# A change to a kernel

A Trainium2 kernel in raw Bass. Each change is traced through the code before it is run; then its result is given, and at the end why.

## The inputs

From the reference program:

~~~python
D_MODEL = 1024
BATCH = 1
SEQ = 256
DEPTH = 2
HEAD_DIM = 64
Q_BLOCK = 128
ROPE_THETA = 10000.0
NORM_EPS = 1e-6
NEG_INF = -1e30
MACARON_WEIGHT = 0.5
FFN_DIM = 2816
MEM_LEN = 256
XA_HEADS = 4
XA_HEAD_DIM = D_MODEL // XA_HEADS
MLA_HEADS = 4
MLA_Q_LORA = 192
MLA_KV_LORA = 128
MLA_NOPE_DIM = 64
MLA_ROPE_DIM = 32
MLA_V_DIM = 64
NSA_HEADS = 4
NSA_CMP_LEN = 32
NSA_CMP_STRIDE = 16
NSA_CMP_HIDDEN = 256
NSA_SEL_LEN = 64
NSA_SEL_BLOCKS = 8
NSA_SEL_Q_BLOCK = 64
NSA_WINDOW = 256
NSA_FORCE_SCORE = 1e4
FOX_HEADS = 4
S5_WIDTH = 256
S5_GROUP = 16
S5_GROUPS = S5_WIDTH // S5_GROUP
S5_STATE = 64
S5_DT_MIN = 1e-3
S5_DT_MAX = 1e-1
N_MIXERS = 4
GROUP_WIDTH = 256
MIX_WIDTH = N_MIXERS * GROUP_WIDTH
MLA_IN = MLA_Q_LORA + MLA_KV_LORA + MLA_ROPE_DIM
NSA_IN = NSA_HEADS * HEAD_DIM + 6 * HEAD_DIM + 3 * NSA_HEADS
FOX_IN = 3 * FOX_HEADS * HEAD_DIM + FOX_HEADS
S5_IN = S5_WIDTH
IN_WIDTH = MLA_IN + NSA_IN + FOX_IN + S5_IN
~~~

The reference program's inputs, by name, type and shape:

~~~text
x: float32 [1, 256, 1024]
mem: float32 [1, 256, 1024]
ffn1_pre_g: float32 [2, 1024]
ffn1_w_gate: float32 [2, 1024, 2816]
ffn1_w_up: float32 [2, 1024, 2816]
ffn1_w_down: float32 [2, 2816, 1024]
ffn1_post_g: float32 [2, 1024]
mix_pre_g: float32 [2, 1024]
mix_w_in: float32 [2, 1024, 2032]
mla_q_norm_g: float32 [2, 192]
mla_w_uq: float32 [2, 192, 384]
mla_kv_norm_g: float32 [2, 128]
mla_w_ukv: float32 [2, 128, 512]
nsa_cmp_pos: float32 [2, 2, 32, 64]
nsa_phi_w1: float32 [2, 2, 2048, 256]
nsa_phi_b1: float32 [2, 2, 256]
nsa_phi_w2: float32 [2, 2, 256, 64]
nsa_gate_b: float32 [2, 12]
fox_f_b: float32 [2, 4]
s5_lambda_re: float32 [2, 16, 64]
s5_lambda_im: float32 [2, 16, 64]
s5_log_dt: float32 [2, 16]
s5_b_re: float32 [2, 16, 64, 16]
s5_b_im: float32 [2, 16, 64, 16]
s5_c_re: float32 [2, 16, 16, 64]
s5_c_im: float32 [2, 16, 16, 64]
s5_d: float32 [2, 16, 16]
s5_glu_w: float32 [2, 256, 256]
s5_glu_b: float32 [2, 256]
mix_group_g: float32 [2, 4, 256]
mix_w_out: float32 [2, 1024, 1024]
mix_post_g: float32 [2, 1024]
xa_pre_g: float32 [2, 1024]
xa_mem_g: float32 [2, 1024]
xa_w_q: float32 [2, 1024, 1024]
xa_w_kv: float32 [2, 1024, 2048]
xa_w_o: float32 [2, 1024, 1024]
xa_post_g: float32 [2, 1024]
ffn2_pre_g: float32 [2, 1024]
ffn2_w_gate: float32 [2, 1024, 2816]
ffn2_w_up: float32 [2, 1024, 2816]
ffn2_w_down: float32 [2, 2816, 1024]
ffn2_post_g: float32 [2, 1024]
~~~

## The kernel

This version passes the check below. Parts that the changes do not touch are left out, as marked.

~~~python
from contextlib import ExitStack
import numpy as np
import concourse.bass as bass
from concourse import mybir
F32 = mybir.dt.float32
F32R = mybir.dt.float32r
ALU = mybir.AluOpType
ACT = mybir.ActivationFunctionType
AX = mybir.AxisListType
DEPTH, S, D, F = 2, 256, 1024, 2816
P = 128
TT = S // P
KT = D // P
UC = 256
UNIT = KT * UC
FU = F // UC
# ... lines 17 to 22 left out
G5, C5, ST5 = 16, 16, 64
PAIRS = G5 // 2
C2 = 2 * C5
CH = 4
NCH = S // CH
# ... lines 28 to 30 left out
I_CQ, I_CKV, I_KPE, I_NQ = 0, 192, 320, 352
I_KC, I_VC, I_KSL, I_VSL, I_KW, I_VW, I_G = 608, 672, 736, 800, 864, 928, 992
I_FQ, I_FK, I_FV, I_FF, I_S5, I_END = 1004, 1260, 1516, 1772, 1776, 2032
# ... lines 34 to 41 stand in the diff
M_O = M_Q + 4
N_MID = M_O + 4
SLOTS = 3
N_UNITS = 2 * 3 * FU + N_MID
FFN_AT = (0, 3 * FU + N_MID)
def slot_of(u, l):
    return (u + l * N_UNITS) % SLOTS, u // SLOTS, sum(v - 3 * FU not in PHI_UNITS for v in range(u % SLOTS, u, SLOTS))
SLOT_USES = [len(range(s, N_UNITS, SLOTS)) for s in range(SLOTS)]
SPLITS = [sum(v - 3 * FU not in PHI_UNITS for v in range(s, N_UNITS, SLOTS)) for s in range(SLOTS)]
_at = 0
def _cols(n):
    global _at
    _at += n
    return _at - n
C_FFN1, C_MIX, C_XA, C_MEM, C_FFN2, C_GRP = (_cols(KT) for _ in range(6))
C_GLUB, C_PHIB, C_QN, C_KVN = _cols(2), _cols(4), _cols(2), _cols(1)
C_LR, C_LI, C_LDT = (_cols(PAIRS) for _ in range(3))
C_POS, C_GB, C_FB = _cols(2 * CMP_KT), _cols(3 * H), _cols(H)
# ... lines 60 to 66 stand in the diff
K_CNEG, K_C01 = _cols(TT * NC_CMP), _cols(TT * NC_CMP)
K_NCC, K_NSS, K_MCC, K_MSS = _cols(TT * HD), _cols(TT * HD), _cols(TT * MLA_R), _cols(TT * MLA_R)
K_MJ, K_MQ, K_HALF, K_FOLD = _cols(CH + 1), _cols(NCH), _cols(3), _cols(NC_CMP)
# ... lines 70 to 97 left out
def program(nc, x, memory, weights, cols, mats, post, consts, out, mem_scratch):
    ctx = ExitStack()
    with ctx:
# ... lines 101 to 113 left out
        pmat = sb("pmat", NMAT)
# ... lines 115 to 124 left out
        zone = sb("zone", 8192)
        rope_t = sb("rope_t", 1024)
        st = sb("st", 160)
        small = sb("small", 576)
        PS = ctx.enter_context(nc.psum_tensor("PS", [P, 8 * 512], F32))
        def bank(b, n=1):
            return PS[:, b * 512:(b + n) * 512]
        def v3(ap_, how_, **kw):
            return ap_.rearrange(how_, **kw)
        ident = con[:, K_ID:K_ID + P]
# ... lines 135 to 161 left out
        s_b4 = [v3(zone[:, i * 1024:(i + 1) * 1024], "p (g n) -> p g n", g=PAIRS) for i in range(2)]
        s_t0 = v3(zone[:, 2048:3072], "p (g r c) -> p g r c", g=PAIRS, r=CH)
        s_cs = [v3(zone[:, 3072 + i * 512:3584 + i * 512], "p (g q) -> p g q", g=PAIRS) for i in range(2)]
        s_c = [v3(zone[:, 4096 + i * 1280:5376 + i * 1280], "p (g j c) -> p g j c", g=PAIRS, j=CH + 1)
# ... lines 166 to 218 left out
        sem, growth = {}, {}
# ... lines 220 to 228 left out
        unit_done = [signal(f"unit_done{s}", SLOT_USES[s]) for s in range(SLOTS)]
        for name, n in dict(
# ... lines 231 to 233 left out
                gu_half=2 * FU, tanh_done=4 * FU, gate_out=4 * FU, hid_done=4 * FU, hid_t=2 * FU, hid_hi_done=2 * FU, hid_split=2 * FU,
                dt_done=1, expo_ready=1, ang_ready=1, trig_done=1, s5_c_done=1, s5_w_done=1,
                proj_done=9, proj_half=4, s5_us=1, s5_u_dve=1, s5_t=1, s5_lb_act=1, s5_lb_dve=1, s5_k=1, s5_kd=1,
# ... lines 237 to 271 left out
            def at(self, name, n):
                return sem[name], self.l * growth[name] + n + CREDIT.get(name, 0)
# ... lines 274 to 283 left out
        def ffn_unit(l, f, role, i=0):
            du, i0 = dict(first=(0, 0), second=(1, 0), a=(2, 1), b=(3, 1), down=(4, 0), last=(3 * FU - 1, 0))[role]
            s, n, ns = slot_of(FFN_AT[f] + du, l)
            return s, i + (n - i0), i + (ns - i0)
        FILL = [0, 16, 32, 40, 48, 56, 60]
# ... lines 289 to 302 left out
        def y_done(l, q):
            s, n, _ = (ffn_unit(l, 0, "last"), mid(l, M_OUT + 3), mid(l, M_O + 3), ffn_unit(l, 1, "last"))[q]
            return unit_done[s], n + 1
# ... lines 306 to 313 left out
            return vn[:, g - 1, t] if g in (1, 2) else (vm if g == 0 else vf)[:, t, hh]
        s1 = v3(bank(2, 2), "p (h s) -> p h s", h=H)
# ... lines 316 to 322 stand in the diff
        hid_f = hid_hi[:, :].bitcast(F32)
        w_f = [w[:, :].bitcast(F32) for w in w_hi]
        block = ctx.enter_context(nc.Block())
        @block.sync
        def _(sp):
# ... lines 328 to 330 left out
            for l in range(DEPTH):
                E = Engine(sp, "sp", l)
                def load(s, unit):
                    sp.dma_start(raw[s][:, :], weights[l * N_UNITS + unit]).then_inc(sem[raw_in[s]], 16)
                def ffn_loads(f):
# ... lines 336 to 339 left out
                    if l == 0 and f == 0:
                        quarter, half = UNIT // 4, UNIT // 2
                        sp.dma_start(raw[0][:, 0:quarter], weights[0][:, 0:quarter]).then_inc(s_first, 16)
                        sp.dma_start(raw[0][:, quarter:half], weights[0][:, quarter:half]).then_inc(s_second, 16)
                        sp.dma_start(raw[0][:, half:], weights[0][:, half:]).then_inc(sem[raw_in[0]], 16)
                        sp.dma_start(raw[1][:, 0:half], weights[1][:, 0:half]).then_inc(s_third, 16)
                        sp.dma_start(raw[1][:, half:], weights[1][:, half:]).then_inc(sem[raw_in[1]], 16)
# ... lines 347 to 358 left out
                for m in range(N_MID):
                    s, n, ns = mid(l, m)
                    if m - SLOTS in PHI_UNITS:
                        sp.wait_ge(*E.at(unit_done[s], n))
# ... lines 363 to 369 left out
                    sp.wait_ge(sem["h_done"], DEPTH * growth["h_done"] + CREDIT["h_done"] - 2 + t + q)
# ... lines 371 to 373 left out
        def _(pool):
# ... lines 375 to 383 left out
            half = con[:, K_HALF:K_HALF + 1]
# ... lines 385 to 412 left out
                def tt(o, a, b, op):
                    E.step(g.tensor_tensor(o, a, b, op))
# ... lines 415 to 536 left out
        def _(act):
            a = nc.scalar
            for l in range(DEPTH):
                E, N = Engine(act, "act", l), Engine(act, "act", l + 1)
                def split(s, n, ns):
                    act.wait_ge(*E.at(unit_done[s], n))
                    act.wait_ge(*E.at(raw_in[s], n * 16 + 16))
                    for c_ in (slice(0, UNIT // 2), slice(UNIT // 2, UNIT)):
                        a.activation(w_hi[s][:, c_], raw[s][:, c_], ACT.Copy).then_inc(sem[hi_done[s]], 1)
                def next_split(s):
                    act.wait_ge(*N.at(unit_done[s], 0))
                    act.wait_ge(*N.at(raw_in[s], 16))
                    for c_ in (slice(0, UNIT // 2), slice(UNIT // 2, UNIT)):
                        a.activation(w_hi[s][:, c_], raw[s][:, c_], ACT.Copy).then_inc(sem[hi_done[s]], 1)
                def split_mid(m):
                    split(*mid(l, m))
# ... lines 553 to 572 left out
                def fill_hi(p):
                    n, fi, gc = PRE[p]
                    for k in range(KT):
                        act.wait_ge(*E.at("xt_ready", XT_AT[p] + k + 1))
                        a.activation(xh3[:, k], row_tile(k), ACT.Copy, scale=pcol[:, gc + k:gc + k + 1]).then_inc(sem["x_hi_done"], 1)
                def fill_hi_of(p, t, ks):
                    n, fi, gc = PRE[p]
                    for k in ks:
                        act.wait_ge(*E.at("xt_ready", XT_AT[p] + KT * t + k + 1))
                        a.activation(xh3[:, k, t * P:(t + 1) * P], tok_tile(t, k), ACT.Copy,
                                     scale=pcol[:, gc + k:gc + k + 1]).then_inc(sem["x_hi_done"], 1)
                def tanh_of(f, i, t):
                    n = PRE[3 * f][0]
                    if t == 0:
                        act.wait_ge(*E.at("gu_half", i + (f * FU + 1)))
                    else:
                        s, n_, _ = ffn_unit(l, f, "second") if isinstance(i, int) and i == 0 else ffn_unit(l, f, "b", i)
                        act.wait_ge(*E.at(unit_done[s], n_ + 1))
# ... lines 591 to 594 left out
                def hid_to_hi(f, i, to):
                    act.wait_ge(*E.at("hid_t", i + (f * FU + 1)))
                    a.activation(to, bank(6), ACT.Copy).then_inc(sem["hid_hi_done"], 1)
                def ffn_piece(f, i, last):
# ... lines 599 to 601 left out
                    if l == 0 and f == 0 and isinstance(i, int) and i == 1:
                        act.wait_ge(b_t, 1)
                        a.activation(zone[:, 0:2048], PS[:, 0:4 * 512], ACT.Copy).then_inc(b_tc, 1)
                        act.wait_ge(b_tc, 1)
                        act.dma_start(mem_scratch, zone[:, 0:2048]).then_inc(s_memst, 16)
                    split(*ffn_unit(l, f, "last") if last else ffn_unit(l, f, "a", i + 1))
                    tanh_of(f, i, 1)
                    if not last:
                        split(*ffn_unit(l, f, "b", i + 1))
# ... lines 611 to 619 stand in the diff
                        tanh_of(f, 0, 1)
                        act.wait_ge(s_mem, 16)
# ... lines 622 to 624 left out
                    else:
                        split(*ffn_unit(l, f, "a", 1))
# ... lines 627 to 634 stand in the diff
                    hid_to_hi(f, FU - 1, x_hi[:, 0:2 * S])
                def load_gain(n):
# ... lines 637 to 639 left out
                if l == 0:
                    act.wait_ge(s_con0, 16)
                    a.activation(st[:, 0:1], ident[:, 0:1], ACT.Copy)
                    act.wait_ge(x_in[0], 32)
                    fill_hi_of(0, 0, range(1))
                    for q in range(4):
                        act.wait_ge(*((s_first, 16), (s_second, 16), E.at(raw_in[0], 16), E.at(raw_in[0], 16))[q])
                        c_ = slice(q * UNIT // 4, (q + 1) * UNIT // 4)
                        a.activation(w_hi[0][:, c_], raw[0][:, c_], ACT.Copy).then_inc(sem[hi_done[0]], 1)
                        fill_hi_of(0, 0, range(q + 1, q + 2))
                    fill_hi_of(0, 0, range(5, 6))
                    for q in range(2):
                        act.wait_ge(*((s_third, 16) if q < 1 else E.at(raw_in[1], 16)))
                        c_ = slice(q * UNIT // 2, (q + 1) * UNIT // 2)
                        a.activation(w_hi[1][:, c_], raw[1][:, c_], ACT.Copy).then_inc(sem[hi_done[1]], 1)
                    fill_hi_of(0, 0, range(6, KT))
                    h_square(0, 0)
                    a.activation(dt_, pcol[:, C_LDT:C_LDT + PAIRS], ACT.Exp).then_inc(sem["dt_done"], 1)
                else:
                    fill_hi_of(0, 0, range(6))
                    h_square(0, 0)
                    a.activation(dt_, pcol[:, C_LDT:C_LDT + PAIRS], ACT.Exp).then_inc(sem["dt_done"], 1)
                    fill_hi_of(0, 0, range(6, KT))
                ffn_first(0)
                if l == 0:
                    act.dma_start(pmat[:, :], mats[0]).then_inc(s_pmat, 16)
# ... lines 666 to 670 left out
                a.activation(magj, laj, ACT.Exp)
                act.wait_ge(*E.at("ang_ready", 1))
                E.step(a.activation(proj[:, 0:552], nsa_q[:, 0:552], ACT.Abs))
                quarter = con[:, K_HALF + 2:K_HALF + 3]
                a.activation(snj, nsa_q[:, 0:40], ACT.Sin)
# ... lines 676 to 681 stand in the diff
                ffn_piece(0, FU - 1, True)
                ffn_tail(0)
# ... lines 684 to 686 left out
                fill_hi_of(1, 0, range(6))
                h_square(1, 0)
                fill_hi_of(1, 0, (6, 7))
                fill_hi_of(1, 1, range(6))
                def evac(g, t):
                    if t == 0:
                        act.wait_ge(*E.at("proj_half", g + 1))
                    else:
                        s, n, _ = mid(l, 2 * g + 1 if g else 0)
                        act.wait_ge(*E.at(unit_done[s], n + 1))
                    if g == 0:
                        act.wait_ge(*E.at("rstd_done", RSTD[N_PM] + t + 1))
                    r_, at = rstd[N_PM][:, t:t + 1], 0
                    for lo, hi in IN_GROUPS[g]:
                        src = bank(t if g else (4, 1)[t])[:, at:at + hi - lo]
                        at += hi - lo
                        if lo == I_FF:
                            to = flog[:, t]
                        elif lo == I_FV:
                            to, src = vf[:, t, :, 0:HD], v3(src, "p (h d) -> p h d", h=H)
                        else:
                            to = pr3[:, t, lo:hi]
                        i = a.activation(to, src, ACT.Copy, scale=r_)
                    i.then_inc(sem["proj_done"], 1)
                evac(0, 0)
                fill_hi_of(1, 1, (6, 7))
                h_square(1, 1)
                load_gain(1)
                split_mid(2)
                act.wait_ge(*E.at("s5_us", 1))
# ... lines 717 to 739 stand in the diff
                evac(1, 1)
                act.wait_ge(*E.at("proj_done", 5))
# ... lines 742 to 748 left out
                evac(2, 0)
# ... lines 750 to 753 left out
                a.activation(ckv_t, bank(7)[:, 0:S], ACT.Copy, scale=pcol[:, C_KVN:C_KVN + 1]).then_inc(sem["mla_t1c"], 1)
# ... lines 755 to 761 left out
                a.activation(vm[:, :, :, 0:HD], kvp[:, :, :, HD:2 * HD], ACT.Copy).then_inc(sem["mla_nope"], 1)
# ... lines 763 to 765 left out
                a.activation(s_tmp[0], bank(4), ACT.Copy).then_inc(sem["s5_yc"], 1)
                act.wait_ge(s_memst, 16)
                act.dma_start(zone[:, 2048:4096], mem_scratch).then_inc(sem["mem_in"], 16)
                act.wait_ge(*E.at("s5_ga", 1))
                a.activation(s_tmp[2], s_tmp[1], ACT.Tanh, scale=GELU_S).then_inc(sem["s5_th"], 1)
                evac(3, 0)
                act.wait_ge(*E.at("mla_t2", 1))
                a.activation(qk_a[0:MLA_D, 0:H * S], bank(2, 2)[0:MLA_D], ACT.Copy).then_inc(sem["mla_qt"], 1)
# ... lines 774 to 782 left out
                def attention_t(g):
                    act.wait_ge(*E.at("att_t", POS[g] + 1))
                    a.activation(probs_t[:, 0:1024], bank(5, 2), ACT.Copy).then_inc(sem["att_tc_act"], 1)
                def evac_kv(q):
                    s, n, _ = mid(l, KV_UNITS[q])
                    act.wait_ge(*E.at(unit_done[s], n + 1))
                    if q == 4:
                        act.wait_ge(*E.at("x_split", FILL[FI_MEM] + KT))
# ... lines 791 to 804 left out
                def mixer_hi(ks):
                    for k in ks:
                        a.activation(xh3[:, k], group_tile(k), ACT.Copy, scale=pcol[:, C_GRP + k:C_GRP + k + 1]).then_inc(sem["x_hi_done"], 1)
# ... lines 808 to 810 left out
                                     scale=pcol[:, C_MEM + k:C_MEM + k + 1]).then_inc(sem["x_hi_done"], 1)
# ... lines 812 to 820 left out
                for half in range(2):
                    s, n, _ = mid(l, N_IN - 2 + half)
                    act.wait_ge(*E.at(unit_done[s], n + 1))
# ... lines 824 to 827 left out
                for i_ in range(2):
                    i = a.activation(s_tmp[1][:, i_ * S:(i_ + 1) * S], bank(5)[:, i_ * S:(i_ + 1) * S], ACT.Tanh,
                                     scale=0.5, bias=half_b[:, i_:i_ + 1])
                i.then_inc(sem["s5_zt"], 1)
                act.wait_ge(*E.at("gate_x", 1))
                a.activation(gates, gates, ACT.Tanh, scale=0.5).then_inc(sem["gate_th"], 1)
                attention(0)
                act.wait_ge(*E.at("fox_x", 1))
                a.activation(f_b2, f_a, ACT.Exp).then_inc(sem["fox_e"], 1)
                act.wait_ge(*E.at("fox_e", 1))
                a.activation(f_a, f_b2, ACT.Ln, bias=1.0).then_inc(sem["fox_ln"], 1)
                split_mid(10)
                evac_kv(0)
# ... lines 841 to 846 stand in the diff
                                     scale=-1.0 / SCALE[3])
                i.then_inc(sem["fox_nc"], 1)
                evac_kv(2)
                act.wait_ge(*E.at("fox_tq", 1))
                a.activation(qk_a[0:HD, 0:H * S], bank(6, 2)[0:HD], ACT.Copy).then_inc(sem["fox_qt"], 1)
                split_mid(14)
                evac_kv(3)
                attention(3)
# ... lines 855 to 867 stand in the diff
                act.wait_ge(*E.at("s5_out", 1))
                for k in range(2):
                    a.activation(s5_tiles[0][:, k], s_out[:, k], ACT.Copy).then_inc(sem["x_hi_done"], 1)
                split_mid(21)
                act.wait_ge(*E.at("phi_x", 1))
                a.activation(v3(hx2, "p (a n) -> p a n", n=NC_CMP), v3(hx2, "p (a n) -> p a n", n=NC_CMP),
                                 ACT.Tanh, scale=GELU_S).then_inc(sem["phi_th"], 1)
# ... lines 875 to 878 left out
                a.activation(vct[0:NC_CMP], bank(5)[0:NC_CMP, 64:128], ACT.Copy, scale=0.5).then_inc(sem["phi_c"], 1)
# ... lines 880 to 884 left out
                a.activation(cp, cp, ACT.Exp).then_inc(sem["cmp_e"], 1)
                attention_t(2)
                act.wait_ge(*E.at("cmp_t", 1))
                a.activation(probs_t[0:NC_CMP, 0:1024], bank(6, 2)[0:NC_CMP], ACT.Copy).then_inc(sem["cmp_tc"], 1)
# ... lines 889 to 907 left out
                def xa_out(q):
                    act.wait_ge(*E.at("xo", q + 1))
                    a.activation(work[:, q * 512:(q + 1) * 512], bank(XO_BANK[q]), ACT.Copy).then_inc(sem["xoc"], 1)
                for q in range(4):
                    m = M_Q + q
                    split_mid(m + 2)
                    s, n, _ = mid(l, m)
                    act.wait_ge(*E.at(unit_done[s], n + 1))
                    a.activation(proj[:, q * 512:(q + 1) * 512], bank(4 + q % 2), ACT.Copy).then_inc(sem["xq_done"], 1)
                    if q:
                        xa_exp(q - 1)
                def xa_hi(q):
                    act.wait_ge(*E.at("xoc", q + 1))
                    a.activation(x_hi[:, q * 512:(q + 1) * 512], work[:, q * 512:(q + 1) * 512], ACT.Copy).then_inc(sem["x_hi_done"], 1)
# ... lines 922 to 955 left out
        def _(dve):
            v = nc.vector
            for l in range(DEPTH):
                E, N = Engine(dve, "dve", l), Engine(dve, "dve", l + 1)
                def tt(o, x_, y_, op):
                    return v.tensor_tensor(o, x_, y_, op)
                def stt(o, x_, s_, y_, op0, op1):
                    return v.scalar_tensor_tensor(out=o, in0=x_, scalar=s_, in1=y_, op0=op0, op1=op1)
                def split(s, n, ns):
                    for q in range(2):
                        c_ = slice(q * UNIT // 2, (q + 1) * UNIT // 2)
                        dve.wait_ge(*E.at(hi_done[s], ns * 2 + q + 1))
                        last = tt(w_lo[s][:, c_], raw[s][:, c_], w_f[s][:, c_], ALU.subtract)
                    last.then_inc(sem[split_done[s]], 1)
# ... lines 970 to 975 left out
                def split_mid(m):
                    split(*mid(l, m))
# ... lines 978 to 985 left out
                def fill_lo(p):
                    n, fi, gc = PRE[p]
                    for k in range(KT):
                        dve.wait_ge(*E.at("x_hi_done", FILL[fi] + k + 1))
                        stt(xl3[:, k], row_tile(k), pcol[:, gc + k:gc + k + 1], x_f[:, k],
                                ALU.mult, ALU.subtract).then_inc(sem["x_split"], 1)
                def fill_lo_of(at, p, t, ks):
                    n, fi, gc = PRE[p]
                    c_ = slice(t * P, (t + 1) * P)
                    for k in ks:
                        dve.wait_ge(*at("x_hi_done", FILL[fi] + KT * t + k + 1))
                        stt(xl3[:, k, c_], tok_tile(t, k), pcol[:, gc + k:gc + k + 1], x_f[:, k, c_],
                                ALU.mult, ALU.subtract).then_inc(sem["x_split"], 1)
# ... lines 999 to 1002 left out
                def h_update(q, t, j):
# ... lines 1004 to 1006 left out
                    stt(h3[:, t, c_], w3[:, t, c_], rstd[n][:, t:t + 1], h3[:, t, c_],
                        ALU.mult, ALU.add).then_inc(sem["h_done"], 1)
# ... lines 1009 to 1029 left out
                def gate_of(f, i, t):
                    at = (2 * f * FU + t) + i * 2
                    dve.wait_ge(*E.at("tanh_done", at + 1))
                    stt(f_g[:, t], f_th[:, t], 1.0, bank(4 + t)[:, 0:UC], ALU.add, ALU.mult).then_inc(sem["gate_out"], 1)
# ... lines 1034 to 1041 left out
                def ffn_piece(f, i, last):
                    split(*ffn_unit(l, f, "down", i - 1))
                    gate_of(f, i, 0)
                    hid_to_lo(f, i - 1, hid_lo[:, :], hid_f)
                    split(*ffn_unit(l, f, "last") if last else ffn_unit(l, f, "a", i + 1))
                    gate_of(f, i, 1)
                    if not last:
# ... lines 1049 to 1056 stand in the diff
                    if l == 0 and f == 0:
                        dve.wait_ge(b_ss, 1)
                        v.tensor_scalar(ss[N_QM], ss[N_QM], 1.0 / D, EPS, ALU.mult, ALU.add).then_inc(b_var, 1)
# ... lines 1060 to 1064 left out
                if l == 0:
                    fill_lo_of(E.at, 0, 0, range(1))
# ... lines 1067 to 1086 left out
                fill_lo_of(E.at, 1, 1, range(KT))
                split_mid(2)
                s, n, _ = mid(l, 1)
                dve.wait_ge(*E.at(unit_done[s], n + 1))
# ... lines 1091 to 1115 stand in the diff
                tt(s_tmp[0], bank(4), cs, ALU.mult)
                tt(s_tmp[1], bank(5), sn, ALU.mult)
                tt(s_tmp[2], bank(5), cs, ALU.mult)
                E.step(tt(s_tmp[3], bank(4), sn, ALU.mult))
                split_mid(5)
                tt(s_tmp[0], s_tmp[0], s_tmp[1], ALU.add)
                E.step(tt(s_tmp[2], s_tmp[2], s_tmp[3], ALU.subtract))
                v.tensor_tensor_scan(s_tmp[1], kc2[:, :], s_tmp[0], 0.0, ALU.mult, ALU.add)
# ... lines 1124 to 1137 left out
                tt(s_x[1][:, :, 1:NCH + 1], tgq[0], tgq[2], ALU.add).then_inc(sem["s5_x"], 1)
                split_mid(6)
                dve.wait_ge(*E.at("proj_done", 5))
                gb = v3(pcol[:, C_GB:C_GB + 3 * H], "p (b h) -> p b h", b=3)
                tt(gates, v3(pr3[:, :, I_G:I_FQ], "p t (b h) -> p t b h", b=3), bc(gb, 1, TT), ALU.add).then_inc(sem["gate_x"], 1)
# ... lines 1143 to 1162 left out
                tt(k_tok[:, :, :, HD + R2:], bc(r2[:, :, 0, 0:R2], 2, H), bc(r1[:, :, 0, R2:], 2, H), ALU.add).then_inc(sem["mla_tok"], 1)
# ... lines 1164 to 1171 left out
                stt(s_tmp[3], s_tmp[2], 1.0, s_tmp[0], ALU.add, ALU.mult).then_inc(sem["s5_g"], 1)
# ... lines 1173 to 1196 left out
                            x_f[:, k], ALU.mult, ALU.subtract).then_inc(sem["x_split"], 1)
# ... lines 1198 to 1234 left out
                def mixer_lo(n_):
                    dve.wait_ge(*E.at("x_hi_done", FILL[FI_MO] + 2 * n_ + 2))
                    for k in MO_ORDER[2 * n_:2 * n_ + 2]:
                        stt(xl3[:, k], group_tile(k), pcol[:, C_GRP + k:C_GRP + k + 1], x_f[:, k],
                            ALU.mult, ALU.subtract).then_inc(sem["x_split"], 1)
# ... lines 1240 to 1269 left out
                v.tensor_scalar(s5_r, bank(5)[:, 264:264 + TT], 1.0 / 256, EPS, ALU.mult, ALU.add).then_inc(sem["s5_var"], 1)
# ... lines 1271 to 1277 left out
                dve.wait_ge(*E.at("proj_done", 7))
# ... lines 1279 to 1281 left out
                dve.wait_ge(*E.at("s5_var", 1))
                attention_max(3)
# ... lines 1284 to 1293 stand in the diff
                dve.wait_ge(*E.at("grp_sq", 1))
                variance([(grp(ss, 0, 3, 2), 256)])
                split_mid(20)
                group_norm(0, 0, 3, 2)
                dve.wait_ge(*E.at("x_hi_done", FILL[FI_MO] + 2))
                for k in range(2):
                    tt(s5_tiles[1][:, k], s_out[:, k], s5_tiles[0][:, k].bitcast(F32), ALU.subtract).then_inc(sem["x_split"], 1)
# ... lines 1301 to 1310 left out
                stt(hx, hx2, 1.0, hx, ALU.add, ALU.mult).then_inc(sem["phi_hid"], 1)
# ... lines 1312 to 1335 left out
                tt(mo[:, :, 1], mo[:, :, 1], v3(bank(5), "p (t h d) -> p t h d", t=TT, h=H), ALU.add).then_inc(sem["cmp_done"], 1)
# ... lines 1337 to 1360 left out
                def xa_lo(q):
                    dve.wait_ge(*E.at("x_hi_done", FILL[FI_XO] + q + 1))
                    tt(x_lo[:, q * 512:(q + 1) * 512], work[:, q * 512:(q + 1) * 512],
                           x_hi[:, q * 512:(q + 1) * 512].bitcast(F32), ALU.subtract).then_inc(sem["x_split"], 1)
# ... lines 1365 to 1404 left out
        def _(pe):
# ... lines 1406 to 1408 left out
            for l in range(DEPTH):
                E = Engine(pe, "pe", l)
                def mm(o, a_, b_, first, last):
                    return t_.matmul(o, a_, b_, start=first, stop=last)
# ... lines 1413 to 1419 left out
                def unit_feature(s, n, ns, o, fill=None):
                    pe.wait_ge(*E.at(split_done[s], ns + 1))
                    for j in range(2):
                        for k in range(KT):
                            if fill is not None and j == 0:
                                pe.wait_ge(*E.at("x_split", FILL[fill] + k + 1))
# ... lines 1426 to 1428 left out
                    i.then_inc(sem[unit_done[s]], 1)
                def unit_rows(s, ns, tiles, first, last, between=None):
# ... lines 1431 to 1454 left out
                    i.then_inc(sem[unit_done[s]], 1)
# ... lines 1456 to 1471 left out
                                i.then_inc(sem["xt_ready"], 1)
                def row_scale(p):
# ... lines 1474 to 1476 left out
                    for t in range(TT):
                        i = mm(bank(6)[:, t * P:(t + 1) * P], rstd[n][:, t:t + 1].to_broadcast([P, P]), ident, True, True)
# ... lines 1479 to 1491 stand in the diff
                            pe.wait_ge(*E.at(split_done[s], k // 2))
                        q = half * KT // 2 + k
                        if fill is not None:
                            pe.wait_ge(*E.at("x_split", FILL[fill] + KT * t + q + 1))
                        w = slice(k * 2 * UC, (k + 1) * 2 * UC)
                        i = three([((xh3[:, q, c_], xl3[:, q, c_]), (w_hi[s][:, w], w_lo[s][:, w]))], bank(4 + t),
                                  q == 0, q == KT - 1)
                    return i
                def hid_transposed(f, i):
                    pe.wait_ge(s_con, 16)
                    pe.wait_ge(*E.at("hid_done", i * 2 + (2 * f * FU + 2)))
                    for j in range(2):
                        for t in range(TT):
                            o = t_.transpose(bank(6)[:, j * S + t * P:j * S + (t + 1) * P], f_hid[:, t, j * P:(j + 1) * P], ident)
                    o.then_inc(sem["hid_t"], 1)
                def gate_up(f, i):
                    (a_, an, ans), (b_, bn, bns) = (ffn_unit(l, f, r, i) for r in ("a", "b"))
                    for t in range(TT):
                        pe.wait_ge(*E.at("hid_done", i * 2 + (2 * f * FU + t - 1)))
# ... lines 1511 to 1522 stand in the diff
                        if l == 0 and p == 0:
                            pe.wait_ge(x_in[t], 32 if t == 0 else 16)
                        pe.wait_ge(s_con0, 16)
                        pe.wait_ge(*E.at("h_done", 3 * p - 2 + (1 + k // 4 if t else 0)))
                        t_.transpose(tok_tile(t, k), h3[:, t, k * P:(k + 1) * P], ident).then_inc(sem["xt_ready"], 1)
                def gate_up_first(f):
                    p, fill = 3 * f, (FI_F1, FI_F2)[f]
                    a_, b_ = ffn_unit(l, f, "first"), ffn_unit(l, f, "second")
                    keep_clock(7, 2)
                    rows_of(p, 0, range(6))
# ... lines 1533 to 1543 stand in the diff
                    pe.wait_ge(*E.at("hid_split", i + (f * FU + 1)))
                    between = (lambda: hid_transposed(f, FU - 1)) if not last and isinstance(i, int) and i == FU - 2 else None
                    unit_rows(s, ns, last_hid_tiles if last else hid_tiles, first, last, between)
                def mem_transposed():
                    pe.wait_ge(b_xn, 2)
                    mem_t = v3(PS[:, 0:4 * 512], "p (k s) -> p k s", k=KT)
                    for k in range(KT):
                        for t in range(TT):
                            i = t_.transpose(mem_t[:, k, t * P:(t + 1) * P], mem3[:, t, k * P:(k + 1) * P], ident)
                    i.then_inc(b_t, 1)
# ... lines 1554 to 1567 left out
                def first_rows_half(t, ks):
                    s, _, ns = mid(l, 0)
                    pe.wait_ge(*E.at(split_done[s], ns + 1))
                    for k in ks:
                        pe.wait_ge(*E.at("x_split", FILL[FI_MIX] + KT * t + k + 1))
# ... lines 1573 to 1577 left out
                def group_half(g, t, half):
                    s, _, ns = mid(l, 2 * g + half)
                    w = sum(b - a_ for a_, b in IN_GROUPS[g])
                    if half == 0 and 2 * g + t > 2:
                        pe.wait_ge(*E.at("proj_done", 2 * g + t))
# ... lines 1583 to 1587 left out
                    if t == 1:
                        i.then_inc(sem[unit_done[s]], 1)
# ... lines 1590 to 1602 left out
                for j in range(2):
                    for k in range(KT):
                        if j == 0:
                            if k == KT // 2:
                                rows_of(1, 1, (6, 7))
                            pe.wait_ge(*E.at("x_split", FILL[FI_MIX] + KT + k + 1))
                        i = three([((w_hi[s][:, k * UC + j * P:k * UC + (j + 1) * P],
                                     w_lo[s][:, k * UC + j * P:k * UC + (j + 1) * P]), (xh3[:, k], xl3[:, k]))],
                                  bank(5)[:, j * S:(j + 1) * S], k == 0, k == KT - 1)
                i.then_inc(sem[unit_done[s]], 1)
# ... lines 1613 to 1627 stand in the diff
                        i = t_.transpose(bank(4 + 2 * q + g // 4)[:, (g % 4) * P:(g % 4 + 1) * P],
                                         s_w[q][:, g].rearrange("p j c -> p (j c)"), ident)
# ... lines 1630 to 1633 left out
                for q in range(2):
                    for g in range(PAIRS):
                        i = mm(bank(4 + q)[:, g * NCH:(g + 1) * NCH], s_lb[:, q, g], s_u[:, g], True, True)
# ... lines 1637 to 1699 left out
                def phi_unit(q):
                    s, n, _ = mid(l, PHI_UNITS[q])
                    j, half = q // 2, q % 2
# ... lines 1703 to 1737 left out
                def out_rows(q, t, js):
                    s, _, ns = mid(l, M_OUT + q)
# ... lines 1740 to 1907 left out
                s, _, ns = mid(l, M_OUT + 3)
# ... lines 1909 to 1967 left out
def pack(inputs):
# ... lines 1969 to 1977 left out
        at = l * N_UNITS
# ... lines 1979 to 2024 left out
    for l in range(DEPTH):
# ... lines 2026 to 2044 left out
        for q in range(G5):
            pair, e = q // 2, q % 2
            rows, at = slice(e * ST5, (e + 1) * ST5), pair * C2 + e * C5
            m[rows, W_BR + at:W_BR + at + C5] = g["s5_b_re"][l, q]
# ... lines 2049 to 2057 stand in the diff
            "mats": mats, "post": post, "consts": constants()}
def kernel(**inputs):
    import concourse.bacc as bacc
# ... lines 2061 to 2069 left out
~~~

## The check

Each version is built for the chip and then run in the instruction-level simulator with its race detector on. The run must end, and the outputs must be finite and agree with the reference within bounds. A version can fail by a data race, a semaphore race, a deadlock, NaN or inf, wrong values, a read of memory that it has not written, or a refusal by the build. The simulator fills memory that was never written with NaN and refuses most reads of bytes that still belong to an earlier tile. The race detector takes semaphore waits and drains, with what follows from them, as order. Queue order serves between TensorE's matmuls and transposes, except in the row-tile case below; on another engine it does not order a compute instruction's write after an earlier compute instruction's read, whatever the distance. It also counts as data races, when nothing orders them, two engines on one PSUM bank and 32-partition quadrant, reads included; two matmuls from different row tiles of one tiling mode into one bank and quadrant; and two Pool instructions in which different Q7 cores both read or both write the same 16 partitions, the cores being counted from each operand's start partition. A wait on an engine's compute instruction covers its earlier compute instructions. Most reads of SBUF or PSUM bytes last written under another tensor's name are refused, padding included.

## Change 1, to the kernel above

~~~diff
--- before.py
+++ after.py
@@ -34,8 +34,8 @@
 IN_GROUPS = [[(I_KC, I_KW)], [(I_CQ, I_NQ), (I_KW, I_FQ), (I_FF, I_S5)], [(I_NQ, I_KC), (I_FQ, I_FK)],
              [(I_FK, I_FV), (I_FV, I_FF)]]
 N_IN = 2 * len(IN_GROUPS)
-PHI_UNITS = [N_IN + i for i in (3, 5, 8, 10)]
-KV_UNITS = [N_IN + i for i in (0, 1, 2, 4, 6, 7, 9, 11)]
+PHI_UNITS = [N_IN + i for i in (3, 5, 9, 11)]
+KV_UNITS = [N_IN + i for i in (0, 1, 2, 4, 6, 7, 8, 10)]
 KV_BANK = [0] + 7 * [1]
 M_OUT = N_IN + 12
 M_Q = M_OUT + 4
@@ -60,7 +60,7 @@
 NCOL = _at
 _at = 0
 W_UQ, W_UKV, W_GLU, W_PHI2 = _cols(2 * H * MLA_D), _cols(H * 128), _cols(2 * 256), _cols(4 * HD)
-W_BR, W_BI, W_CR, W_CI, W_D = (_cols(PAIRS * C2) for _ in range(5))
+W_BR, W_BI, W_CR, W_CI, W_D = (_cols(n * C2) for n in 4 * [PAIRS] + [2])
 NMAT = _at
 _at = 0
 K_ID, K_ONE, K_TRI, K_MASK = (_cols(P) for _ in range(4))
@@ -316,7 +316,8 @@
         s0 = v3(bank(4), "p (h s) -> p h s", h=H)
         def o_of(g, t):
             return v3(bank((2 if g != 2 else 5) if t else 4)[:, 0:H * 65], "p (h d) -> p h d", h=H)
-        k_ps = v3(bank(2, 2), "p (g n) -> p g n", g=PAIRS)
+        k_ps = v3(bank(2)[:, 0:2 * P], "p (i n) -> p i n", i=2)
+        k_sum = v3(zone[:, 7696:7696 + 2 * P], "p (i n) -> p i n", i=2)
         c_ps = v3(bank(5)[:, 128:256], "p (a n) -> p a n", n=16)
         XT_BANK, XO_BANK = (2, 3, 2, 4), (0, 1, 5, 6)
         x_f = v3(x_hi[:, :].bitcast(F32), "p (k s) -> p k s", k=KT)
@@ -611,9 +612,9 @@
                 def ffn_first(f):
                     if l == 0 and f == 0:
                         fill_hi_of(3 * f, 1, range(6))
+                        fill_hi_of(3 * f, 1, (6, 7))
                         split(*ffn_unit(l, f, "a", 1))
                         tanh_of(f, 0, 0)
-                        fill_hi_of(3 * f, 1, (6, 7))
                         h_square(3 * f, 1)
                         load_gain(3 * f)
                         split(*ffn_unit(l, f, "b", 1))
@@ -627,8 +628,8 @@
                         fill_hi_of(3 * f, 1, range(6))
                         h_square(3 * f, 1)
                         load_gain(3 * f)
+                        fill_hi_of(3 * f, 1, (6, 7))
                         tanh_of(f, 0, 0)
-                        fill_hi_of(3 * f, 1, (6, 7))
                         split(*ffn_unit(l, f, "b", 1))
                         tanh_of(f, 0, 1)
                 def ffn_tail(f):
@@ -676,6 +677,7 @@
                 a.activation(csj, proj[:, 0:40], ACT.Sin, scale=-1.0, bias=quarter)
                 a.activation(zone[:, 3072:3584], proj[:, 40:552], ACT.Sin, scale=-1.0, bias=quarter)
                 a.activation(zone[:, 3584:4096], nsa_q[:, 40:552], ACT.Sin).then_inc(sem["trig_done"], 1)
+                a.activation(st[:, 0:1], ident[:, 0:1], ACT.Tanh)
                 with act.Fori(FU // 2, FU - 1) as i:
                     ffn_piece(0, i, False)
                     act.wait_ge(s_con, 16)
@@ -717,23 +719,23 @@
                 act.wait_ge(*E.at("s5_w_done", 1))
                 u_ps = v3(bank(5), "p (i q r) -> p i q r", i=2, r=CH)
                 u_to = v3(s_u.rearrange("p g q -> p (g q)"), "p (i a q) -> p a i q", i=2, a=4)
-                for j in range(2):
-                    for q in range(4):
+                for q in range(2):
+                    for j in range(CH):
                         i = a.activation(u_to[32 * j:32 * j + 32, q], u_ps[32 * q:32 * q + 32, :, :, CH - 1 - j],
                                          ACT.Copy)
                 i.then_inc(sem["proj_done"], 1)
+                split_mid(3)
+                evac(0, 1)
                 split_mid(4)
-                evac(0, 1)
-                split_mid(3)
                 act.wait_ge(*E.at("s5_t", 1))
                 act.wait_ge(*E.at("s5_k", 1))
                 a.activation(zone[:, 0:1024], bank(4, 2),
                                  ACT.Copy).then_inc(sem["s5_lb_act"], 1)
                 act.wait_ge(*E.at("s5_kd", 1))
                 for j in (2, 3):
-                    i = a.activation(s_t0[32 * j:32 * j + 32, :, CH - 1 - j:CH, :],
-                                     v3(bank(2, 2), "p (g r c) -> p g r c", g=PAIRS, r=CH)
-                                     [32 * j:32 * j + 32, :, 0:j + 1, :], ACT.Copy)
+                    for q in range(4):
+                        i = a.activation(s_t0[32 * j:32 * j + 32, q::4, CH - 1 - j:CH, :],
+                                         v3(k_sum[32 * q:32 * q + 32], "p i (r c) -> p i r c", r=CH)[:, :, 0:j + 1, :], ACT.Copy)
                 i.then_inc(sem["s5_t0_act"], 1)
                 evac(1, 0)
                 split_mid(5)
@@ -841,6 +843,7 @@
                 attention_t(0)
                 evac_kv(1)
                 split_mid(12)
+                a.activation(st[:, 0:1], ident[:, 0:1], ACT.Exp)
                 act.wait_ge(*E.at("fox_cum", 1))
                 for hh in range(H):
                     i = a.activation(ka[HD:HD + 1, hh], bank(5)[32 * hh:32 * hh + 1, 0:S], ACT.Copy,
@@ -855,13 +858,13 @@
                 split_mid(15)
                 attention_t(3)
                 evac_kv(4)
-                split_mid(17)
+                split_mid(16)
                 act.wait_ge(*E.at("nsa_t", 2))
                 a.activation(nsa_q[0:HD, :], bank(6, 2)[0:HD], ACT.Copy).then_inc(sem["nsa_tc_act"], 1)
                 evac_kv(5)
                 attention(1)
+                split_mid(18)
                 attention_t(1)
-                split_mid(19)
                 evac_kv(6)
                 group_squares((0, 2), "att_out", 2)
                 split_mid(20)
@@ -1049,8 +1052,12 @@
                         split(*ffn_unit(l, f, "b", i + 1))
                 def ffn_first(f):
                     fill_lo_of(E.at, 3 * f, 1, range(6))
-                    split(*ffn_unit(l, f, "a", 1))
-                    fill_lo_of(E.at, 3 * f, 1, (6, 7))
+                    if l == 0 and f == 0:
+                        fill_lo_of(E.at, 3 * f, 1, (6, 7))
+                        split(*ffn_unit(l, f, "a", 1))
+                    else:
+                        split(*ffn_unit(l, f, "a", 1))
+                        fill_lo_of(E.at, 3 * f, 1, (6, 7))
                     gate_of(f, 0, 0)
                     split(*ffn_unit(l, f, "b", 1))
                     gate_of(f, 0, 1)
@@ -1091,25 +1098,26 @@
                 keep_row_scale()
                 u_in = v3(bank(5), "p (i s) -> p i s", i=2)
                 tt(u_in, u_in, row_r2, ALU.mult).then_inc(sem["s5_us"], 1)
-                dve.wait_ge(*E.at("proj_done", 2))
+                dve.wait_ge(*E.at("s5_us", 1))
                 u_ps = v3(bank(5), "p (i q r) -> p i q r", i=2, r=CH)
                 u_to = v3(s_u.rearrange("p g q -> p (g q)"), "p (i a q) -> p a i q", i=2, a=4)
-                for j in (2, 3):
-                    for q in range(4):
+                for q in (2, 3):
+                    for j in range(CH):
                         i = v.tensor_copy(u_to[32 * j:32 * j + 32, q], u_ps[32 * q:32 * q + 32, :, :, CH - 1 - j])
                 i.then_inc(sem["s5_u_dve"], 1)
                 dve.wait_ge(*E.at("s5_k", 1))
-                tt(k_ps[:, :, 0:C2], k_ps[:, :, 0:C2], v3(pmat[:, W_D:W_D + PAIRS * C2], "p (g c) -> p g c",
-                                                                g=PAIRS), ALU.add).then_inc(sem["s5_kd"], 1)
+                v.tensor_copy(k_sum[:, :, C2:], k_ps[:, :, C2:])
+                tt(k_sum[:, :, 0:C2], k_ps[:, :, 0:C2], v3(pmat[:, W_D:W_D + 2 * C2], "p (i c) -> p i c", i=2),
+                   ALU.add).then_inc(sem["s5_kd"], 1)
+                split_mid(3)
                 split_mid(4)
-                split_mid(3)
                 dve.wait_ge(*E.at("s5_t", 1))
                 v.tensor_copy(zone[:, 1024:2048], bank(6, 2)).then_inc(sem["s5_lb_dve"], 1)
                 dve.wait_ge(*E.at("s5_kd", 1))
                 for j in (0, 1):
-                    i = v.tensor_copy(s_t0[32 * j:32 * j + 32, :, CH - 1 - j:CH, :],
-                                      v3(bank(2, 2), "p (g r c) -> p g r c", g=PAIRS, r=CH)
-                                      [32 * j:32 * j + 32, :, 0:j + 1, :])
+                    for q in range(4):
+                        i = v.tensor_copy(s_t0[32 * j:32 * j + 32, q::4, CH - 1 - j:CH, :],
+                                          v3(k_sum[32 * q:32 * q + 32], "p i (r c) -> p i r c", r=CH)[:, :, 0:j + 1, :])
                 i.then_inc(sem["s5_t0_dve"], 1)
                 sn, cs = zone[:, 3584:4096], zone[:, 3072:3584]
                 dve.wait_ge(*E.at("s5_v", 1))
@@ -1284,10 +1292,10 @@
                 split_mid(15)
                 attention_copy(3)
                 attention_out(3)
-                split_mid(17)
+                split_mid(16)
                 attention_max(1)
+                split_mid(18)
                 attention_copy(1)
-                split_mid(19)
                 s, n, _ = mid(l, PHI_UNITS[3])
                 dve.wait_ge(*E.at(unit_done[s], n + 1))
                 v.tensor_copy(phi_rows, bank(0)).then_inc(sem["phi_h"], 1)
@@ -1479,13 +1487,15 @@
                     i.then_inc(sem["row_scale"], 1)
                 last_hid_tiles = [(xh3[:, j], xl3[:, j]) for j in range(2)]
                 hid_tiles = [(hid_hi[:, j * S:(j + 1) * S], hid_lo[:, j * S:(j + 1) * S]) for j in range(2)]
-                def gate_up_tile(f, unit, half, t, fill=None):
+                def gate_up_tile(f, unit, half, t, fill=None, between=None):
                     s, _, ns = unit
                     c_ = slice(t * P, (t + 1) * P)
                     by_piece = fill == FI_F1 and l == 0 and t == 0
                     if not by_piece:
                         pe.wait_ge(*E.at(split_done[s], ns + 1))
                     for k in range(KT // 2):
+                        if between and k == KT // 4:
+                            between()
                         if by_piece and half == 0:
                             pe.wait_ge(*E.at(split_done[s], k - 2))
                         elif by_piece and k % 2 == 0:
@@ -1511,12 +1521,12 @@
                         o = gate_up_tile(f, (a_, an, ans), 0, t)
                         if t == 1:
                             o.then_inc(sem[unit_done[a_]], 1)
+                            if l == 0 and f == 0 and isinstance(i, int) and i == 1:
+                                mem_transposed()
                         o = gate_up_tile(f, (b_, bn, bns), 1, t)
                         if t == 0:
                             o.then_inc(sem["gu_half"], 1)
                             hid_transposed(f, i - 1)
-                            if l == 0 and f == 0 and isinstance(i, int) and i == 1:
-                                mem_transposed()
                     o.then_inc(sem[unit_done[b_]], 1)
                 def rows_of(p, t, ks):
                     for k in ks:
@@ -1533,11 +1543,12 @@
                     pe.wait_ge(*E.at("hid_done", 2 * f * FU - 1))
                     gate_up_tile(f, a_, 0, 0, fill)
                     rows_of(p, 0, range(6, KT))
-                    gate_up_tile(f, b_, 1, 0, fill).then_inc(sem["gu_half"], 1)
-                    rows_of(p, 1, range(6))
+                    def next_rows():
+                        pe.wait_ge(*E.at("x_split", FILL[fill] + KT))
+                        rows_of(p, 1, range(6))
+                    gate_up_tile(f, b_, 1, 0, fill, next_rows).then_inc(sem["gu_half"], 1)
                     pe.wait_ge(*E.at("hid_done", 2 * f * FU))
-                    gate_up_tile(f, a_, 0, 1, fill).then_inc(sem[unit_done[a_[0]]], 1)
-                    rows_of(p, 1, range(6, KT))
+                    gate_up_tile(f, a_, 0, 1, fill, lambda: rows_of(p, 1, range(6, KT))).then_inc(sem[unit_done[a_[0]]], 1)
                     gate_up_tile(f, b_, 1, 1, fill).then_inc(sem[unit_done[b_[0]]], 1)
                 def ffn_down(f, i, first, last):
                     s, _, ns = ffn_unit(l, f, "last") if last else ffn_unit(l, f, "down", i)
@@ -1613,15 +1624,17 @@
                 row_scale(1)
                 pe.wait_ge(*E.at("s5_w_done", 1))
                 pe.wait_ge(*E.at("s5_c_done", 1))
-                for g in range(PAIRS):
+                for i_ in range(2):
                     for q in range(2):
-                        i = mm(k_ps[:, g, :], s_b4[q][:, g], s_c[q][:, g, 0:CH], q == 0, q == 1)
+                        for g in range(4 * i_, 4 * i_ + 4):
+                            i = mm(k_ps[g % 4 * C2:(g % 4 + 1) * C2, i_], s_b4[q][:, g, 0:C2], s_c[q][:, g, 0:CH], q == 0, q == 1)
                 i.then_inc(sem["s5_k"], 1)
                 s, _, _ = mid(l, 0)
                 first_rows_half(1, range(KT)).then_inc(sem[unit_done[s]], 1)
                 pe.wait_ge(s_con, 16)
                 pe.wait_ge(*E.at("row_scale_kept", 1))
                 pe.wait_ge(s_con, 16)
+                pe.wait_ge(*E.at("proj_done", 2))
                 pe.wait_ge(*E.at("s5_u_dve", 1))
                 for q in range(2):
                     for g in range(PAIRS):
@@ -2049,9 +2062,8 @@
             m[rows, W_BI + at:W_BI + at + C5] = g["s5_b_im"][l, q]
             m[rows, W_CR + at:W_CR + at + C5] = g["s5_c_re"][l, q].T
             m[rows, W_CI + at:W_CI + at + C5] = g["s5_c_im"][l, q].T
-            for j in range(CH):
-                for i in range(C5):
-                    m[j * C2 + e * C5 + i, W_D + at + i] = g["s5_d"][l, q, i]
+            for i in range(C5):
+                m[pair % 4 * C2 + e * C5 + i, W_D + pair // 4 * C2 + e * C5 + i] = g["s5_d"][l, q, i]
         for n, name in enumerate(("ffn1_post_g", "mix_post_g", "xa_post_g", "ffn2_post_g")):
             post[l * 4 + n] = g[name][l]
     return {"x": g["x"].reshape(S, D), "mem": g["mem"].reshape(S, D), "weights": w, "cols": cols,
~~~

### Trace

1. Hunks in order.
- Unit tables: PHI_UNITS goes from 11,13,16,18 to 11,13,17,19. KV_UNITS goes from ...,15,17,19 to ...,15,16,18.
- `W_D` shrinks from PAIRS*C2=256 columns to 2*C2=64.
- `k_ps` becomes bank 2, columns 0:256. `k_sum` is new at zone 7696:7952.
- ACT `ffn_first`, both branches: the t=1 tiles (6,7) move before `tanh_of`.
- ACT gains a Tanh into `st[:, 0:1]` after the trig, and an Exp into it near fox.
- ACT u copies are split by q. The splits become 3 then 4 around `evac(0, 1)`. The `s_t0` copies now read `k_sum`.
- ACT splits 16 and 18 replace 17 and 19.
- DVE `ffn_first`, the u copies (wait now `s5_us`), the D add, `s_t0`, and splits 16/18.
- PE: `between` in `gate_up_tile`, `mem_transposed` moved, `next_rows`, the K matmuls, and a `proj_done` 2 wait.
- `pack`: new positions of D.

2. Units. With 3*FU=33, slots at l=0 are m%3: 16 in slot 1, 17 in slot 2, 18 in slot 0, 19 in slot 1. `slot_of` excludes PHI units from the split count. ACT and DVE both now split 14, 15, 16, 18, 20 and neither splits 17 or 19, so both counts agree. ACT's split(16) waits for unit 13's completion (phi 1) and split(18) for unit 15's, which `evac_kv(5)` has already waited for. SP's wait `m - SLOTS in PHI_UNITS` moves to loads 20 and 22, which follows the table.

3. Could slot 1 be finished out of order? It needs PE to run kv 6 (unit 16) before phi 3 (unit 19). The PE sequence there is left out. The old numbering put kv 6 at 17 and phi 3 at 18, which is that order if PE follows unit numbers. No printed line contradicts it.

4. K matmuls. `k_ps[g % 4 * C2:...]` with C2=32 gives output starts 0, 32, 64, 96, M=32, N=128 columns. The column tile follows the output's start partition, as the Trainium skill's TensorE page states. K is 128, so the row tiles do not differ.
   Does a start flag wipe an open sum? For i_=0, q=0 starts four groups, g=0..3, in four different quadrants. Then q=1 adds to each. For i_=1, g=4 starts in quadrant 0 and clears the bits of bank 2 there, but g=0 is already finished, and data stays. The PSUM page of the Trainium skill gives the zero region as bank × quadrants written, bits only. The loop order q outside g is sound.

5. Values. The old code added the same D at r=0 to all four 32-row blocks and read K rows 32j for block j. That needs four equal copies of B in `s_b4`, so `0:C2` is one copy. Group g lands at rows 32*(g%4), i=g//4. `s_t0[..., q::4, ...]` takes groups q and q+4, and the source is `k_sum[32 * q:...]` with i=0,1. Shapes on both sides are [32,2,j+1,32]. For g=5, e=1, channel i=3: `pack` writes row 32+16+3 and column 32+16+3, the diagonal of block i=1. Correct.

6. `k_sum` writes. DVE copies columns 32:128 and then adds into 0:32, and the add increments `s5_kd`. Both readers wait for `s5_kd`, and a wait covers earlier instructions of that engine. The add has one PSUM input and one SBUF input, which is legal. Does 7696 collide? `s_c` ends at 4096+2560=6656. Two [8,65] state tensors (`s_x` runs to NCH+1=65) would take 1040 columns and end exactly at 7696. The end, 7952, is under 8192. Other views of this range are left out; the offset looks like free room.

7. u copies. ACT reads bank 5 quadrants 0 and 1; DVE reads 2 and 3. Collisions go by bank × quadrant, so the removed `proj_done` wait is not needed for PSUM. The writes differ in the `a` index (0,1 against 2,3). DVE's in-place scaling of bank 5 is covered by its wait on `s5_us`. PE used to learn of ACT's copies through `s5_u_dve`; it now waits for `proj_done` 2 directly (evac(0,0) is 1, the u copies 2).

8. ACT also waits for `s5_w_done` before writing `s_u`, and DVE formerly inherited that through `proj_done`. Is DVE's new write of `s_u` ordered after the S5 weight work? DVE's chain is `keep_row_scale`, then PE's `row_scale(1)`, which PE issues before its own `s5_w_done` wait. `row_scale` reads rstd. Pool holds a `half` constant, so Pool may well make rstd, and a wait on it would cover any earlier Pool work. Both the place of `s_u` and Pool's order are left out. This stays open, a possible race only if `s_u` overlays Pool scratch.

9. Split order 3, 4. ACT split(3) waits for unit 0's completion. PE reaches that after `s5_w_done`, `s5_c_done` and the K matmuls, none of which needs ACT's later work. DVE now splits 3 then 4, the same order. No cycle.

10. `gate_up_first`. Tiles are signalled one by one while PE transposes the next, so neighbours need separate banks. Outside gate banks 4 and 5, six banks remain, which fits `range(6)` with 6 and 7 reusing two of them. `next_rows` runs at k=2 of half 1 (q=6) and waits for x_split KT=8, so every t=0 tile has been read by then. The second `between` runs after the waits for KT+1 and KT+2, so tiles 0 and 1 of t=1 are free for 6 and 7 if they reuse those banks. The tile map is left out.
    Deadlock? ACT's fill (6,7) waits for transposes that PE issues after a_ at t=1, q=0,1; these need x_split 10, from DVE's `range(6)` fill, which comes first on DVE in both branches. In the else branch ACT's split(a,1) precedes its t=1 fills, so DVE's split does not block. `tanh_of` needs `gu_half`, which PE issues earlier still. Closed.

11. `mem_transposed` moves after a_ at t=1 of piece 1. ACT waits for `b_t` before its split(a,2); PE's b tile at t=1 needs neither. Waiting later for `b_xn` adds no cycle. Banks 0–3 must be released before the first down product. That wait is left out, and no wait between the two positions could have supplied it.

12. Dummy activations. `ident` was waited for through `s_con0`. `st[:, 0:1]` was already a dummy target at the start. If it is also a statistic, the most natural one is the first norm's, used up before the middle of FFN1 and rewritten by ACT's next `h_square(0, 0)`. The map of `st` is left out. No printed line shows a live value there.

13. Weighing. The matmul flags, the D layout, quadrants, the added `proj_done` 2 wait and the KT wait in `next_rows` all fit together. The riskiest new access is DVE's write of `s_u` without `proj_done`. Its PSUM side closes on disjoint quadrants, while its SBUF side rests on unseen Pool order. If the version fails, a data race there is the likeliest form. The printed lines show no certain fault, so a pass is forecast.

Verdict before the run: it passes the check (chance of passing: 66 in 100).

### Result

The version passed the check. It also gave the right result on a Trainium2 chip.

## Why change 1 passed

A near version failed with a data race:

~~~text
PsumBankConflict: PSUM bank conflict (core 0): PE WRITE(PS) and the earlier Activation READ(PS) both use PSUM bank 6, partitions 0-31, and nothing orders them: the earlier instruction is Activation instruction #15 and engine PE is only synchronized with Activation instructions through #12.
Prior Instruction I-1136 : ACT Activation wait:S[xt_ready]>=8 out=[dt.float32r@x_hi_set+1792:[[2048, 128], [1, 128]]] in=[dt.float32@PS_set+3072:[[4096, 128], [1, 128]], 0, dt.float32@pcol_set+7:[[129, 128], [1, 1]], 0] func=ActivationFunctionType.Copy  update:S[x_hi_done]++1
[cut]
~~~

From that version to this one:

~~~diff
--- before.py
+++ after.py
@@ -1544,5 +1544,8 @@
                     gate_up_tile(f, a_, 0, 0, fill)
                     rows_of(p, 0, range(6, KT))
-                    gate_up_tile(f, b_, 1, 0, fill, lambda: rows_of(p, 1, range(6))).then_inc(sem["gu_half"], 1)
+                    def next_rows():
+                        pe.wait_ge(*E.at("x_split", FILL[fill] + KT))
+                        rows_of(p, 1, range(6))
+                    gate_up_tile(f, b_, 1, 0, fill, next_rows).then_inc(sem["gu_half"], 1)
                     pe.wait_ge(*E.at("hid_done", 2 * f * FU))
                     gate_up_tile(f, a_, 0, 1, fill, lambda: rows_of(p, 1, range(6, KT))).then_inc(sem[unit_done[a_[0]]], 1)
~~~

The tightest place is in `gate_up_first`: PE transposes the tiles of t=1 into PSUM in the middle of the b_ product of t=0. `between` runs when `k == KT // 4`, that is k=2, before the wait for q=6. By then PE has waited only for x_split FILL+6, so tiles 6 and 7 of t=0 may still be unread by ACT.

The line that keeps it right is `pe.wait_ge(*E.at("x_split", FILL[fill] + KT))` in `next_rows`. DVE's eighth split follows its wait for the eighth `x_hi_done`, so all ACT reads of t=0 are done.

The near version calls `rows_of(p, 1, range(6))` without that wait. Its message names ACT #15, reading `PS_set+3072` (6*512, bank 6) with `pcol_set+7` after `S[xt_ready]>=8`: tile 7 of t=0. Counting ACT's `if l == 0` block from the dummy copy as 1, fill 7 is 15 and the first half of the unit 1 split is 12, the point PE had reached. The PE write is likely one of the six t=1 transposes; the message does not print it.

The deciding rule is the check's and the message's: a PE write and an ACT read of one bank and quadrant need an order. The PSUM page calls such an overlap a hardware error.

The trace in hindsight. The forecast was right. Step 10 decided it: it places `next_rows` at q=6 and closes it with the wait for 8, "so every t=0 tile has been read by then". Step 13 ranked DVE's write of `s_u` as riskiest, but the near run failed at the place that step 10 closed. Its second call, at x_split 10, rested on "The tile map is left out"; the message fixes only tile 7 of t=0 in bank 6. Steps 3, 6, 8, 11 and 12 also rested on left-out lines: PE's unit order, the zone range at 7696, Pool's order before `s_u`, the release of banks 0 to 3, and the map of `st`. The pass settles each for this program in the simulator; the chip run shows only a right result.

To carry over. When PE transposes for the next half are moved inside a running product, count which tile waits have been passed at the exact k where they are issued, and compare with every tile whose PSUM bank the new writes reuse.
